# A change to a kernel

A Trainium2 kernel in raw Bass. Each change is traced through the code before it is run; then its result is given, and at the end why.

## The inputs

From the reference program:

~~~python
D_MODEL = 1024
BATCH = 1
SEQ = 2048
DEPTH = 1
D_MIX = D_MODEL
NORM_EPS = 1e-6
GLA_HEADS = 4
GLA_DK = 64
GLA_DV = 128
GLA_KW = GLA_HEADS * GLA_DK
GLA_VW = GLA_HEADS * GLA_DV
GLA_GATE_RANK = 16
GLA_TAU = 16.0
GLA_CHUNK = 64
RWKV_HEAD = 64
RWKV_W = D_MIX - GLA_VW
RWKV_HEADS = RWKV_W // RWKV_HEAD
RWKV_DECAY_RANK = 64
RWKV_A_RANK = 64
RWKV_GN_EPS = 64e-5
GLA_SPLITS = (GLA_KW, GLA_KW, GLA_VW, GLA_GATE_RANK, GLA_VW)
RWKV_SHIFT_SPLITS = (RWKV_W, RWKV_W, RWKV_W, RWKV_DECAY_RANK, RWKV_A_RANK)
GLA_IN = sum(GLA_SPLITS)
RWKV_SHIFT_W = sum(RWKV_SHIFT_SPLITS)
RWKV_IN = RWKV_SHIFT_W + RWKV_W
IN_WIDTH = GLA_IN + RWKV_IN
GRID_W = 64
CTX_LEN = 256
N_MIXERS = 3
MIX_SHORTCONV = 0
MIX_HYENA = 1
MIX_ATTN = 2
CONV_W = 3
EPS = 1e-6
HY_ORDER = 2
HY_EMB = 33
HY_BANDS = (HY_EMB - 1) // 2
HY_FILTER_HIDDEN = 64
HY_FAST_DECAY = 0.3
HY_SLOW_DECAY = 1.5
HY_TARGET = 1e-2
HEAD_DIM = 128
N_Q_HEADS = D_MODEL // HEAD_DIM
N_KV_HEADS = 2
AXIS_DIM = HEAD_DIM // 2
def setup_inputs(seed=0):
    out = dict(first_inputs(seed))
    for name, value in second_inputs(seed + 1).items():
        if name != "x":
            out[name + "_2"] = value
    return out
def setup_inputs(seed=0):
    import zlib
    import numpy as np
    out = dict(_drawn_inputs(seed))
    spreads = {}
    factors = {'gla_gate_bias': 3.004,
     'rwkv_w_up': 3.572,
     'rwkv_a0': 3.399,
     'rwkv_k_k': 2.676,
     'rwkv_ln_w': 2.889,
     'rwkv_ln_b': 6.505,
     'ada_b_2': 3.568,
     'norm_g_2': 4.091}
    for name, (base, spread) in spreads.items():
        noise = np.random.default_rng([zlib.crc32(name.encode()), seed]).standard_normal(out[name].shape)
        drawn = base * np.exp(spread * noise) if base else spread * noise
        out[name] = jnp.asarray(drawn.astype(out[name].dtype))
    for name, factor in factors.items():
        out[name] = (out[name] * factor).astype(out[name].dtype)
    return out
~~~

## The kernel

This version passes the check below. Parts that the changes do not touch are left out, as marked.

~~~python
from contextlib import ExitStack
import numpy as np
import concourse.bass as bass
from concourse import mybir
F32 = mybir.dt.float32
U32 = mybir.dt.uint32
ALU = mybir.AluOpType
ACT = mybir.ActivationFunctionType
AX = mybir.AxisListType
P = 128
T = 2048
D = 1024
KD = D // P
TT = T // P
EARLY = 4
# ... lines 16 to 18 left out
C = 64
# ... lines 20 to 46 left out
def semaphores(nc, ctx, names):
    return {name: ctx.enter_context(nc.semaphore(f"{ctx.name}_{name}")) for name in names}
# ... lines 49 to 55 left out
def sb(nc, ctx, name, shape, dt=F32):
    return ctx.enter_context(nc.sbuf_tensor(f"{ctx.name}_{name}", shape, dt))
def sb_end(nc, ctx, name, shape, dt=F32):
    return ctx.enter_context(nc.sbuf_tensor(f"{ctx.name}_{name}", shape, dt, side="right"))
def wait_for(engine, semaphore, value):
    if not isinstance(value, int) or value > 0:
        engine.wait_ge(semaphore, value)
def rwkv(nc, k, cols_buf, x, norm_w_col, c_col, w_in, w_up, a_up, cols, mu_lora_col, mT):
# ... lines 64 to 67 left out
    with Phase("rw") as ctx:
        s = semaphores(nc, ctx, [
            "small", "first", "c_col", "ones", "silu", "derived", "x0", "x1", "x2", "x3", "xsq", "xvar", "xsd", "rstd", "scaled", "scaled_a", "x_turned", "h", "h_hi", "h_lo",
            "hs0", "hs1", "hs2", "hs3", "w0", "w1", "w2", "w_hi", "w_lo", "job",
# ... lines 72 to 78 left out
        wraw, w_lo, w_hi = [[whole[:, i * D:(i + 1) * D].rearrange("p (kb n) -> p kb n", n=P) for i in range(3)] for whole in (cols_buf.w, cols_buf.w_lo, cols_buf.w_hi)]
# ... lines 80 to 109 left out
        qp, gt, hh = [sb(nc, ctx, n, [P, 2, 2, 64]) for n in ("Qp", "GT", "H")]
# ... lines 111 to 119 left out
        STRAIGHT, ACROSS = 5, 4
# ... lines 121 to 131 left out
        job, before = {}, []
# ... lines 133 to 158 left out
        def ahead_at(n):
# ... lines 160 to 163 left out
            return [whole[:, at] for whole in (cols_buf.w, cols_buf.w_hi, cols_buf.w_lo)]
        with nc.Block() as block:
            @block.tensor
            def _(pe):
# ... lines 168 to 186 left out
                def product(i, name, parts):
                    q, n = i // HP, windex[(i, name)]
                    if parts[0] == 0:
                        begin((name, i))
                        pe.wait_ge(s["w_lo"], n + 1)
                    psum = bank[RB[job[(name, i)] % 2]]
                    hi, lo = w_hi[n % 3], w_lo[n % 3]
# ... lines 194 to 246 left out
                def turn(j):
# ... lines 248 to 256 left out
                    for n, src in enumerate((PR[i % 2][:, blk, 0, :], BB[i % 2][:, bs], KT[i % 2][:, bs], V[i % 2][:, bs])):
                        mm = nc.tensor.transpose(bank[7][:, n * P:(n + 1) * P], src, k.ident[:])
                    mm.then_inc(s["tr"], 1)
                def scores(f):
# ... lines 261 to 264 left out
                    for jj in range(2):
                        blk = 2 * (f % 2) + jj
                        for m, src in enumerate((BB[i % 2], KT[i % 2])):
                            for h, c in quads:
                                o = jj * 256 + m * P
                                mm = nc.tensor.matmul(bank[1 + h][heads2[c], o:o + P], src[heads2[h], blk * P + c * C:blk * P + c * C + C],
# ... lines 271 to 448 left out
            def _(sp):
                def load(n):
# ... lines 451 to 454 left out
                    if n >= 3:
                        former, of = order[n - 3]
                        sp.wait_ge(s["job"], job[(of, former)] + 1)
# ... lines 458 to 480 left out
                sp.dma_start(k.mask_sb[:], k.mask_in[:, 0:k.same_at]).then_inc(s["first"], 16)
# ... lines 482 to 707 left out
            def _(dve):
# ... lines 709 to 880 left out
                def keep_level(g, l):
# ... lines 882 to 885 left out
                    src = bank[STRAIGHT][:, 0:256].rearrange("p (j a t) -> p j a t", j=2, a=2)[:, :, which, :]
                    nc.vector.tensor_tensor(dst, dst, src, ALU.add).then_inc(s["t"], 1)
                    if l == LEVELS - 1:
                        dst = inv[g % 2][:, 2:4, 1, :]
                        src = bank[STRAIGHT][:, 384:512].rearrange("p (j t) -> p j t", j=2)
                    else:
                        dst = inv[g % 2][:, 2:4, :, :]
                        src = far_update.rearrange("p a (j t) -> p j a t", t=C)
                    nc.vector.tensor_tensor(dst, dst, src, ALU.add).then_inc(s["t"], 1)
# ... lines 895 to 927 left out
                nc.vector.tensor_tensor(w_lo[0], wraw[0], w_hi[0].bitcast(F32), ALU.subtract).then_inc(s["w_lo"], 1)
# ... lines 929 to 987 left out
            def _(pool):
                lm = mk("levels").rearrange("p (l t) -> p l t", t=C)
                def split_lo(n):
# ... lines 991 to 993 left out
                    nc.gpsimd.tensor_tensor(w_lo[n % 3], wraw[n % 3], w_hi[n % 3].bitcast(F32), ALU.subtract).then_inc(s["w_lo"], 1)
# ... lines 995 to 1031 left out
                pool.wait_ge(s["w_lo"], 1)
# ... lines 1033 to 1051 left out
def gla(nc, k, cols_buf, w_in, gate_up, gate_bias_col, norm_col, mT, ada_w, ada_b, w_next):
# ... lines 1053 to 1055 left out
    with Phase("gl") as ctx:
        s = semaphores(nc, ctx, [
            "wl", "par", "wl_hi", "wl_lo", "w_v", "w_k", "w_q", "w_g0", "w_g1", "w_hi", "w_lo", "h0", "h1", "h_hi", "h_lo", "job",
# ... lines 1059 to 1065 left out
        for at, n, width in ((0, "v", 2 * P), (2 * D, "k", P)):
            b_raw[n], b_lo[n], b_hi[n] = [whole[:, at:at + KD * width].rearrange("p (kb n) -> p kb n", n=width) for whole in (cols_buf.w, cols_buf.w_lo, cols_buf.w_hi)]
# ... lines 1068 to 1099 left out
        job, before = {}, []
# ... lines 1101 to 1111 left out
        with nc.Block() as block:
            @block.tensor
            def _(pe):
# ... lines 1115 to 1124 left out
                def weights_ready(n):
                    if n >= READY:
                        pe.wait_ge(s["w_lo"], n - READY + 1)
# ... lines 1128 to 1323 left out
            def _(act):
# ... lines 1325 to 1334 left out
                def next_hi(i, kbs=range(4)):
                    act.wait_ge(next_w[i], 16)
                    for kb in kbs:
# ... lines 1338 to 1457 left out
            def _(dve):
                go = Line(dve, s["chain_v"])
                def low_w(n):
                    dve.wait_ge(s["w_hi"], n - READY + 1)
                    name = blocks[n % NB]
                    nc.vector.tensor_tensor(b_lo[name], b_raw[name], b_hi[name].bitcast(F32), ALU.subtract).then_inc(s["w_lo"], 1)
# ... lines 1464 to 1470 left out
                def next_lo(i, kbs=range(4)):
                    for kb in kbs:
# ... lines 1473 to 1569 left out
                        low_w(NB)
                    if u == NU - 1:
                        next_lo(1)
                    log_sigmoid(u, 0)
                    if u + 1 < NU:
                        for p in range(4):
                            low_h(u + 1, p)
                    if u == Q - 1:
                        low_w(NB + 1)
                    if u == NU - 1:
                        keep_scores(u)
                        states(u)
                    log_sigmoid(u, 1)
                c = NU - 1
                tokens_lo(0)
                next_lo(0, (0, 1))
                dve.wait_ge(s["lsg"], 2 * NU)
                combine(c)
                next_lo(0, (2, 3))
                tokens_lo(1)
        meet(nc, s)
def each_step(engine, step, early=None):
    early = early if early is not None else [False]
# ... lines 1593 to 1604 stand in the diff
def is_tile(t):
    return not isinstance(t, int) or 0 <= t < TT
class Columns:
    def __init__(self, nc, ctx):
        sb_end(nc, ctx, "to_64_bytes", [P, 8])
        with Phase("plain") as plain:
            self.x = sb_end(nc, plain, "columns", [P, 2, 4 * D])
        self.lo, self.hi = [sb_end(nc, ctx, n, [P, 2, 4 * D], mybir.dt.float32r) for n in ("columns_lo", "columns_hi")]
    def weights(self, nc, ctx):
        with Phase("plain") as plain:
            self.w = sb_end(nc, plain, "weights", [P, 3 * D])
        self.w_lo, self.w_hi = [sb_end(nc, ctx, n, [P, 3 * D], mybir.dt.float32r) for n in ("weights_lo", "weights_hi")]
        self.v = self.w[:, 0:2 * D].rearrange("p (kb n) -> p kb n", n=2 * P)
        self.k = self.w[:, 2 * D:3 * D].rearrange("p (kb n) -> p kb n", n=P)
        self.tokens, self.tokens_hi, self.tokens_lo = [[whole[:, i * D:(i + 1) * D].rearrange("p (kb t) -> p kb t", t=P) for i in range(2)]
                                                       for whole in (self.w, self.w_hi, self.w_lo)]
        self.out_hi, self.out_lo = [whole[:].rearrange("p i (kb n) -> p (i kb) n", n=D) for whole in (self.hi, self.lo)]
    def output_passes(self, nc, psum, t, kb, b, first, last):
        n = slice(b * 512, (b + 1) * 512)
        nc.tensor.matmul(psum, self.tokens_lo[t][:, kb, :], self.out_hi[:, kb, n], start=first, stop=False)
        nc.tensor.matmul(psum, self.tokens_hi[t][:, kb, :], self.out_lo[:, kb, n], start=False, stop=False)
        if last:
            return nc.tensor.matmul(psum, self.tokens_hi[t][:, kb, :], self.out_hi[:, kb, n], start=False, stop=False)
class Ahead:
    def __init__(self, nc, ctx, w_in):
        F32R = mybir.dt.float32r
        shapes = [("hT", [P, KD, T]), ("differences", [P, 2, KD // 2, 512])]
        with Phase("plain") as plain:
            self.plain, self.diff = [sb(nc, plain, n, shape) for n, shape in shapes]
# ... lines 1634 to 1636 left out
def out_product(nc, k, mT, w, resid, gate_row, norm_row, scale_row, shift_row, store, turn_dst, g_col, cols_dram, final, ahead=None, cols_buf=None):
# ... lines 1638 to 1642 left out
    with Phase("op" if first else "oq") as ctx:
        names = ["w0", "w1", "w2", "w3", "w_hi", "w_lo", "rows", "m0", "m1", "m_hi", "m_lo", "x0", "x1", "y", "y_read", "lat", "sq", "var", "sd", "rstd",
                 "sq2", "var2", "sd2", "rstd2", "scaled", "cols", "cols_turned", "shift", "gain", "gain_row", "h", "turned", "kept", "st_lat0", "st_lat1",
                 "next_w", "differences"]
# ... lines 1647 to 1660 left out
        if first:
            w_hi, w_lo = cols_buf.out_hi, cols_buf.out_lo
        else:
            w_hi, w_lo = [sb(nc, ctx, n, [P, KD, D], F32R) for n in ("w_hi", "w_lo")]
# ... lines 1665 to 1683 left out
        split_ahead = lambda t: isinstance(t, int) and t < THERE
# ... lines 1685 to 1688 left out
        hidden = ahead.plain if first else None
        quarter = lambda c: (slice(None), slice(c % 2 * 4, c % 2 * 4 + 4), half(c // 2))
        loaded = (s["w0"], s["w1"], s["w2"], s["w3"])
        with nc.Block() as block:
            @block.sync
            def _(sp):
                if first:
                    sp.dma_start(x[:, 0, :], resid[at(0), :]).then_inc(x_in[0], 16)
                else:
# ... lines 1698 to 1701 left out
                    for c in range(2, 4):
                        if c == 3:
                            sp.wait_ge(s["w_lo"], 1)
                        sp.dma_start(raw[c], wv[quarter(c)]).then_inc(loaded[c], 16)
                if first:
# ... lines 1707 to 1709 left out
                    sp.dma_start(ahead.w_raw[:], ahead.w_next).then_inc(s["next_w"], 16)
# ... lines 1711 to 1738 left out
                for i in range(2):
                    sp.wait_ge(st_lat[i], 16 * TT // 2)
                    if not first:
                        sp.wait_ge(st_h[i], 16 * TT // 2)
            @block.tensor
            def _(pe):
                def product(t, odd, b):
# ... lines 1746 to 1748 left out
                    for kb in range(KD):
                        psum = bank[2 * odd + b][:]
                        if not first and isinstance(t, int) and t == 0 and kb % 4 == 0:
                            pe.wait_ge(s["w_lo"], 2 * b + kb // 4 + 1)
                        nc.tensor.matmul(psum, m_lo[odd][:, kb, :], w_hi[:, kb, half(b)], start=(kb == 0), stop=False)
                        nc.tensor.matmul(psum, m_hi[odd][:, kb, :], w_lo[:, kb, half(b)], start=False, stop=False)
                        mm = nc.tensor.matmul(psum, m_hi[odd][:, kb, :], w_hi[:, kb, half(b)], start=False, stop=(kb == KD - 1))
                    mm.then_inc(s["y"], 1)
                def step(t, odd, pair):
# ... lines 1758 to 1762 left out
                    if first and isinstance(t, int) and t == 1:
# ... lines 1764 to 1769 left out
                    if is_tile(t - 2):
                        if isinstance(t, int) and t == 2:
# ... lines 1772 to 1833 left out
            def _(dve):
# ... lines 1835 to 1841 left out
                    nc.vector.reciprocal(stat[:, odd, c + 3:c + 4], stat[:, odd, c + 2:c + 3]).then_inc(rstd, 1)
                    dve.wait_ge(rstd, t + 1)
                def keep(t):
                    for b in range(2):
                        dve.wait_ge(s["turned"], 2 * t + b + 1)
                        if first:
                            for j in range(4):
                                kb = 4 * b + j
                                ins = nc.vector.tensor_scalar(hidden[:, kb, at(t)], bank[4 + b][:, j * P:(j + 1) * P],
                                                              gain[:, kb:kb + 1], shift[:, kb:kb + 1], ALU.mult, ALU.add)
                        else:
                            wait_for(dve, s["quarters"], t)
                            ins = nc.vector.tensor_copy(hT2[:, 4 * b:4 * b + 4, :], bank[4 + b][:].rearrange("p (k t) -> p k t", t=P))
                        ins.then_inc(s["kept"], 1)
                def softmax(t, odd, pair):
                    dve.wait_ge(s["logit"], t + 1)
                    nc.vector.tensor_reduce(ls[:, odd, 2:3], bank[6][:, 0:NE], AX.X, ALU.max).then_inc(s["largest"], 1)
                    dve.wait_ge(s["largest"], t + 1)
                    nc.vector.tensor_scalar(ls[:, odd, 0:1], ls[:, odd, 2:3], -1.0, None, ALU.mult).then_inc(s["less"], 1)
                    dve.wait_ge(s["exp"], t + 1)
                    nc.vector.reciprocal(ls[:, odd, 3:4], ls[:, odd, 1:2]).then_inc(s["sum"], 1)
                    dve.wait_ge(s["sum"], t + 1)
                    nc.vector.tensor_scalar(turn_dst[:, odd, :].rearrange("p t e -> p (t e)")[:, bass.ds(pair * NE, NE)], lg[:, odd, :], ls[:, odd, 3:4], None, ALU.mult).then_inc(s["aff"], 1)
# ... lines 1865 to 1873 stand in the diff
                    nc.vector.tensor_tensor(b12, b22, b12, ALU.subtract).then_inc(s["differences"], 1)
                    nc.vector.tensor_tensor(t2, b22, t1, ALU.subtract).then_inc(s["differences"], 1)
                for c in () if first else range(4):
                    dve.wait_ge(s["w_hi"], c + 1)
                    nc.vector.tensor_tensor(w_lo[quarter(c)], raw[c], w_hi[quarter(c)].bitcast(F32), ALU.subtract).then_inc(s["w_lo"], 1)
                    if c == 0:
                        split(0, 0)
                if not first:
                    split(1, 1)
                    dve.wait_ge(s["w_lo"], 4)
                dve.wait_ge(s["rows"], ROWS)
                if not first:
                    nc.vector.scalar_tensor_tensor(row_g[:], row_g[:], 1.0, gated[:], ALU.add, ALU.mult).then_inc(s["gain_row"], 1)
                    dve.wait_ge(s["gain_row"], 1)
                def step(t, odd, pair):
                    if is_tile(t + 1) and not is_first(t):
                        split(t + 1, 1 - odd)
                    if first and isinstance(t, int) and t == 2:
                        dve.wait_ge(s["cols_turned"], 1)
                        nc.vector.tensor_copy(shift[:], bank[7][:, 0:KD]).then_inc(s["shift"], 1)
                        dve.wait_ge(s["shift"], 1)
                        nc.vector.scalar_tensor_tensor(gain[:], bank[7][:, KD:2 * KD], 1.0, g_sb[:], ALU.add, ALU.mult).then_inc(s["gain"], 1)
                        dve.wait_ge(s["gain"], 1)
                    for b in range(2):
                        if is_tile(t):
                            if b == 0:
                                dve.wait_ge(x_in[odd], pair * 16 + 16)
                            dve.wait_ge(s["y"], 2 * t + b + 1)
                            if first:
                                nc.vector.tensor_tensor(x[:, odd, half(b)], x[:, odd, half(b)], bank[2 * odd + b][:], ALU.add).then_inc(s["y_read"], 1)
                            else:
                                wait_for(dve, s["lat"], t)
                                nc.vector.tensor_tensor(gated[:, half(b)], bank[2 * odd + b][:], row_a[:, half(b)], ALU.mult).then_inc(s["y_read"], 1)
                        if b == 0:
                            if is_tile(t - 2):
                                keep(t - 2)
                            if not first and is_tile(t - 3):
                                softmax(t - 3, 1 - odd, pair - 2 + odd)
                    if is_tile(t):
                        if not first:
                            dve.wait_ge(s["y_read"], 2 * t + 2)
                            nc.vector.tensor_tensor(x[:, odd, :], x[:, odd, :], gated[:], ALU.add).then_inc(s["lat"], 1)
                    if is_tile(t):
                        inverse_root(t, odd, 0, s["sq"], s["var"], s["sd"], s["rstd"])
                        if first:
                            nc.vector.scalar_tensor_tensor(x[:, odd, :], x[:, odd, :], stat[:, odd, 3:4], row_a[:], ALU.mult, ALU.mult).then_inc(s["lat"], 1)
                            inverse_root(t, odd, 4, s["sq2"], s["var2"], s["sd2"], s["rstd2"])
# ... lines 1921 to 1928 stand in the diff
                            nc.vector.scalar_tensor_tensor(h[:, odd, :], x[:, odd, :], stat[:, odd, 3:4], row_g[:], ALU.mult, ALU.mult).then_inc(s["scaled"], 1)
                            dve.wait_ge(s["scaled"], t + 1)
                            nc.vector.tensor_tensor(h[:, odd, :], h[:, odd, :], row_s[:], ALU.add).then_inc(s["h"], 1)
                each_step(dve, step, early)
        meet(nc, s)
def short_conv(nc, k, ahead, w_in, conv_col, zT):
    wv = w_in.rearrange("(kb p) n -> p kb n", p=P)
    F32R = mybir.dt.float32r
    H, HALF = KD // 2, T // 2
    PAIRS, GROUPS = KD // 2, 2
    UNITS = GROUPS * PAIRS * 3
# ... lines 1940 to 1946 stand in the diff
        s = semaphores(nc, ctx, ["raw", "par", "w_hi", "w_sum", "w_lo", "t_hi", "t_sum", "t_lo", "u", "p1", "c11", "c22", "ended", "chain_v", "conv", "stored"])
        t_hi = sb(nc, ctx, "tokens_hi", [P, 7, H, QT], F32R)
# ... lines 1949 to 1954 stand in the diff
        gv = sb(nc, ctx, "gated", [P, 2, HALF + 3])
        acc = sb(nc, ctx, "conv", [P, 2, HALF + 1])
        um = sb(nc, ctx, "u", [P, QT])
        tmp = sb(nc, ctx, "part", [P, QT])
        cw = sb(nc, ctx, "conv_cols", [P, KD * 3])
        last_gv = sb(nc, ctx, "last_gated", [P, PAIRS, 2, 2])
        last_u = sb(nc, ctx, "last_u", [P, PAIRS, 2])
        bank = k.bank
        raw = ahead.w_raw
        def parts(n):
            return n // (3 * PAIRS), n // 3 % PAIRS, n % 3
        def of_tokens(both, diff, fourth, g, piece):
            a = g * HALF
            where = {B11: (0, a), T3: (0, a + QT), B21: (H, a), B22: (H, a + QT)}
            if piece in where:
                kb, at = where[piece]
                return both[:, kb:kb + H, at:at + QT]
            return fourth[:] if piece == T4 else diff[:, 0 if piece == T1 else 1, :, :]
        def tokens(g, piece):
            return of_tokens(ahead.plain, ahead.diff, t4, g, piece)
        def tokens_lo(g, piece):
            return of_tokens(ahead.lo, ahead.diff_lo, t4_lo, g, piece)
# ... lines 1977 to 1982 stand in the diff
        with nc.Block() as block:
            @block.sync
            def _(sp):
                sp.dma_start(cw[:].rearrange("p (b c) -> p b c", c=3), conv_col.rearrange("b p c -> p b c")).then_inc(s["par"], 16)
                def store(n):
                    g, c, _ = parts(n)
                    sp.wait_ge(s["ended"], n + 1)
                    cols, of = (slice(0, HALF - 1), slice(1, HALF)) if g == 0 else (slice(HALF - 1, T), slice(0, HALF + 1))
                    sp.dma_start(zT[2 * c:2 * c + 2, :, cols].rearrange("b p t -> p b t"), acc[:, :, of]).then_inc(s["stored"], 16)
# ... lines 1992 to 1998 stand in the diff
                sp.wait_ge(s["par"], 16)
                sp.wait_ge(s["stored"], 16 * GROUPS * PAIRS)
            @block.tensor
            def _(pe):
                for n in range(UNITS):
                    g, c, i = parts(n)
                    for at in range(7):
                        psum = x(n, BANK_OF[at])[:]
                        more = at >= 4
                        pe.wait_ge(s["t_lo"], 7 * g + at + 1)
                        pe.wait_ge(s["w_lo"], 7 * n + LO_ORDER.index(at) + 1)
                        if at == 0 and n >= 2:
                            pe.wait_ge(s["ended"], n - 1)
                            if parts(n - 2)[2] == 0:
                                pe.wait_ge(s["c11"], (n - 2) // 3 + 1)
                        if at == 4:
                            pe.wait_ge(s["p1"], n + 1)
                        if at >= 5:
                            pe.wait_ge(s["c22"], 2 * n + at - 4)
                        hi, lo = t_hi[:, at], tokens_lo(g, at)
                        for kb in range(H):
                            nc.tensor.matmul(psum, w_lo[:, at, kb, :], hi[:, kb, :], start=(kb == 0 and not more), stop=False, skip_group_check=more)
                            nc.tensor.matmul(psum, w_hi[:, at, kb, :], lo[:, kb, :], start=False, stop=False, skip_group_check=more)
                            mm = nc.tensor.matmul(psum, w_hi[:, at, kb, :], hi[:, kb, :], start=False, stop=(kb == H - 1), skip_group_check=more)
                        mm.then_inc(s["u"], 1)
            @block.scalar
            def _(act):
                def weights_hi(n, piece):
# ... lines 2027 to 2033 stand in the diff
                    nc.scalar.activation(w_hi[:, piece], src, ACT.Copy).then_inc(s["w_hi"], 1)
                def turned_hi(g, piece):
                    if g:
                        act.wait_ge(s["u"], 7 * (UNITS // 2 - 1) + piece + 1)
                        if piece in (T1, T3, T2, T4):
                            act.wait_ge(s["t_sum"], 2 + (T1, T3, T2, T4).index(piece))
                    elif piece == T4:
                        act.wait_ge(s["t_sum"], 1)
                    nc.scalar.activation(t_hi[:, piece], tokens(g, piece), ACT.Copy).then_inc(s["t_hi"], 1)
                def keep_p1(n):
                    act.wait_ge(s["u"], 7 * n + 1)
                    wait_for(act, s["ended"], n)
                    nc.scalar.activation(um[:], x(n, 0)[:], ACT.Copy).then_inc(s["p1"], 1)
                def keep_c11(n):
                    act.wait_ge(s["u"], 7 * n + 5)
                    wait_for(act, s["conv"], 6 * (n // 3))
                    nc.scalar.activation(gv[:, 0, 2:2 + QT], x(n, 0)[:], ACT.Copy).then_inc(s["c11"], 1)
                for piece in range(7):
                    if piece == S4:
                        keep_p1(0)
                    weights_hi(0, piece)
                    turned_hi(0, piece)
                for n in range(UNITS):
                    switch, more = n == UNITS // 2 - 1, n + 1 < UNITS
                    if n:
                        weights_hi(n, S4)
                        if n == UNITS // 2:
                            turned_hi(1, B22)
                        keep_p1(n)
                    for piece in (A11, S1, S3, S2):
                        if switch:
                            turned_hi(1, piece)
                        if more:
                            weights_hi(n + 1, piece)
                    if n % 3 == 0:
                        keep_c11(n)
                    for piece in (A12, A22):
                        if more:
                            weights_hi(n + 1, piece)
                        if switch:
                            turned_hi(1, piece)
            @block.vector
# ... lines 2076 to 2095 stand in the diff
                    if g:
                        dve.wait_ge(s["u"], 7 * (UNITS // 2 - 1) + piece + 1)
                        dve.wait_ge(s["t_sum"], 1 + (T1, T3, T2, T4).index(piece))
                    nc.vector.tensor_tensor(tokens(g, piece), tokens(g, one), tokens(g, other), ALU.subtract).then_inc(s["t_sum"], 1)
                def turned_lo(g, piece):
                    dve.wait_ge(s["t_hi"], 7 * g + piece + 1)
                    wait_for(dve, s["t_sum"], {B11: 2 * g, T1: 4 * g, T3: 0, T2: 1 + 4 * g, B21: 1 + 4 * g, T4: 0, B22: 4 * g}[piece])
                    nc.vector.tensor_tensor(tokens_lo(g, piece), tokens(g, piece), t_hi[:, piece].bitcast(F32), ALU.subtract).then_inc(s["t_lo"], 1)
                def target(n, f, th):
                    if parts(n)[2] == 2:
                        return acc[:, f, 1 + th * QT:1 + (th + 1) * QT]
                    return gv[:, f, 2 + th * QT:2 + (th + 1) * QT]
                def save_u(n, f):
                    g, c, i = parts(n)
                    if g == 0 and i == 2:
                        go.put(nc.vector.tensor_copy(last_u[:, c, f:f + 1], tmp[:, QT - 1:QT]))
                def middle(n):
                    dve.wait_ge(s["u"], 7 * n + 4)
                    dve.wait_ge(s["p1"], n + 1)
                    go(nc.vector.tensor_tensor(um[:], um[:], x(n, 1)[:], ALU.add))
                    dst = target(n, 1, 1)
                    first = parts(n)[2] == 0
                    part = dst if first else tmp[:]
                    go(nc.vector.tensor_tensor(part, um[:], x(n, 2)[:], ALU.add), s["c22"])
                    go(nc.vector.tensor_tensor(part, part, x(n, 3)[:], ALU.add), s["c22"])
                    if not first:
                        save_u(n, 1)
                        go(nc.vector.tensor_tensor(dst, dst, tmp[:], ALU.mult))
# ... lines 2124 to 2133 left out
                    if parts(n)[2] == 0:
                        go(nc.vector.tensor_tensor(dst, um[:], x(n, m)[:], ALU.add), signal)
                        return
                    go(nc.vector.tensor_tensor(tmp[:], um[:], x(n, m)[:], ALU.add))
                    if f == 0:
                        save_u(n, 0)
                    go(nc.vector.tensor_tensor(dst, dst, tmp[:], ALU.mult), signal)
                def convolve(n):
                    g, c, _ = parts(n)
                    if g == 0:
                        go.put(nc.vector.tensor_copy(last_gv[:, c], gv[:, :, HALF:HALF + 2]))
                    else:
                        go(nc.vector.tensor_copy(gv[:, :, 0:2], last_gv[:, c]))
                    wait_for(dve, s["stored"], 16 * (n // 3))
                    tap = lambda f, m: cw[:, (2 * c + f) * 3 + m:(2 * c + f) * 3 + m + 1]
                    for f in range(2):
                        nc.vector.tensor_scalar(acc[:, f, :], gv[:, f, 0:HALF + 1], tap(f, 0), None, ALU.mult).then_inc(s["conv"], 1)
                    for m in (1, 2):
                        for f in range(2):
                            dve.wait_ge(s["conv"], 6 * (n // 3) + 2 * m + f - 1)
                            nc.vector.scalar_tensor_tensor(acc[:, f, :], gv[:, f, m:HALF + 1 + m], tap(f, m), acc[:, f, :], ALU.mult, ALU.add).then_inc(s["conv"], 1)
                    dve.wait_ge(s["conv"], 6 * (n // 3) + 6)
                    if g:
# ... lines 2157 to 2210 stand in the diff
                        turned_lo(1, T3)
                    corner(n)
                    if more:
                        weights_lo(n + 1, A12)
                    rest(n, 1, 2)
                    if more:
                        weights_lo(n + 1, A22)
                    if switch:
                        turned_sum(1, T4)
                rest(UNITS - 1, 0, 3, s["ended"])
        meet(nc, s)
def choose(nc, k, aff, made, scratch, marks, beside):
    HIGH, LOW = 8, 7
    F32R = mybir.dt.float32r
    BF16 = mybir.dt.bfloat16
    with Phase("ch") as ctx:
        s = semaphores(nc, ctx, ["consts", "chain_v", "spread", "counted", "summed", "listed", "before", "placed", "turned", "rounded", "candidates", "counted_act"])
        same = sb(nc, ctx, "same_expert", [P, 2 * P])
        same_r = sb(nc, ctx, "same_expert_rounded", [P, P], F32R)
        seg, hi, key, gt, eq, gs, qs, pick = [scratch[:, n // 4, n % 4 * 256:n % 4 * 256 + 256] for n in range(8)]
        bits = sb(nc, ctx, "bits", [P, 256], U32)
        junk = marks[:].rearrange("p a b -> p (a b)").bitcast(BF16)
        ones = sb(nc, ctx, "ones", [P, 256])
        rest = sb(nc, ctx, "gate_rest", [P, TT, NE])
        step3 = sb(nc, ctx, "steps", [P, 3])
# ... lines 2236 to 2248 left out
        with nc.Block() as block:
# ... lines 2250 to 2254 left out
            def _(act):
                for r in range(HIGH + LOW):
                    act.wait_ge(s["candidates"], r + 1)
                    with nc.allow_low_precision(reason="a sum of 256 signs is a whole number up to 256 and exact"):
# ... lines 2259 to 2261 left out
            def _(dve):
# ... lines 2263 to 2266 left out
                def parts(r):
                    if r == 0:
                        dve.wait_ge(made.s["consts"], 16)
                        for n in range(2):
                            go.put(nc.vector.tensor_copy(part(n), made.place[:].rearrange("p (t n) -> p t n", n=2)[:, :, n:n + 1].to_broadcast([P, TT, NE])))
# ... lines 2272 to 2368 left out
class Choice:
    def __init__(self, nc, ctx, k, s, idx_all, gate_all):
        self.nc, self.k, self.s = nc, k, s
        self.at = sb(nc, ctx, "place_in_list", [P, TT, NE])
        self.place = sb(nc, ctx, "tile_and_row", [P, 2 * TT])
        self.parts = sb(nc, ctx, "token_parts", [P, TT, NE, 5], mybir.dt.bfloat16)
        self.count = sb(nc, ctx, "one_to_256", [P, CAP], mybir.dt.bfloat16)
        self.hot = sb(nc, ctx, "one_hot", [P, TT, CAP], mybir.dt.bfloat16)
        self.at_now = sb(nc, ctx, "place_now", [P, TT])
        self.parts_now = sb(nc, ctx, "parts_now", [P, TT, 5], mybir.dt.bfloat16)
# ... lines 2379 to 2389 left out
    def multiply(self, pe, e):
        nc, s = self.nc, self.s
        for h in range(2):
            for t in range(TT):
                if h == 0:
                    pe.wait_ge(s["hot"], e * TT + t + 1)
                mm = nc.tensor.matmul(self.listed[:, h, :], self.hot[:, t, h * P:(h + 1) * P], self.parts_now[:, t, :], start=(t == 0), stop=(t == TT - 1))
# ... lines 2397 to 2402 left out
    def first(self, dve):
# ... lines 2404 to 2406 left out
        for t in range(TT):
            self.mark(dve, t)
        self.keep(dve, 0)
def experts(nc, k, wg, wu, wd, aff, idx_all, gate_all, out):
# ... lines 2411 to 2413 left out
    CH, LOADED, SPLIT, W = 12, 4, 6, KD * 256
    F32R = mybir.dt.float32r
    with Phase("ex") as ctx:
# ... lines 2417 to 2423 left out
        w_lo = [sb(nc, ctx, f"w_lo{i}", [P, W], F32R) for i in range(SPLIT)]
# ... lines 2425 to 2430 left out
        hid = sb(nc, ctx, "hidden", [P, 2, CAP])
# ... lines 2432 to 2440 left out
        def load(sp, e, c):
# ... lines 2442 to 2444 left out
            if c < 8:
                src = views[c % 2][e, :, :, (c // 2) * 256:(c // 2 + 1) * 256]
                dst = dst.rearrange("p (kb f) -> p kb f", f=256)
            else:
                dst = dst.rearrange("p (kb d) -> p kb d", d=D)
                src = dv[:, bass.ds(e * KD + (c - 8) * 2, 2), :]
            sp.dma_start(dst, src).then_inc(loads[c % LOADED], 16)
# ... lines 2452 to 2454 left out
        def split_lo(dve, e, c):
            dve.wait_ge(s["hi"], e * CH + c + 1)
            nc.vector.tensor_tensor(w_lo[c % SPLIT][:], raw[:, c % LOADED, :], w_hi[c % SPLIT][:].bitcast(F32), ALU.subtract).then_inc(s["lo"], 1)
# ... lines 2458 to 2474 left out
        class Beside:
            def sync(self, sp):
                sp.dma_start(made.place[:], k.mask_in[:, k.row_at:k.row_at + 2 * TT]).then_inc(s["consts"], 16)
# ... lines 2478 to 2486 left out
        with nc.Block() as block:
# ... lines 2488 to 2531 left out
            def _(pe):
# ... lines 2533 to 2539 left out
                def turn(e, last):
                    pe.wait_ge(s["x_lo"], e * 4 + 4)
                    for f in range(KD):
# ... lines 2543 to 2548 left out
                        for half in range(2):
# ... lines 2550 to 2552 left out
                            for kb in range(KD):
                                o = kb * 256 + (f % 2) * P
                                mm = passes(bank[2 * (f % 2) + half][:, 0:CAP], w_hi[c % SPLIT][:, o:o + P], w_lo[c % SPLIT][:, o:o + P],
# ... lines 2556 to 2564 left out
                    for f in range(KD):
# ... lines 2566 to 2569 left out
                        for h in range(2):
                            hs = slice(h * P, (h + 1) * P)
                            for b in range(2):
                                o = (f % 2) * D + b * 512
                                mm = passes(bank[4 + 2 * h + b][:], h_hi[:, f, hs], h_lo[:, f, hs], w_hi[c % SPLIT][:, o:o + 512],
                                            w_lo[c % SPLIT][:, o:o + 512], f == 0, f == KD - 1)
# ... lines 2576 to 2581 left out
            def _(act):
                def keep(n, at, src):
                    nc.scalar.activation(x_hi[at], src, ACT.Copy).then_inc(s["x_hi"], 1)
                def first(n, at, src):
                    act.wait_ge(s["turned"], n + 1)
                    keep(n, at, src)
# ... lines 2588 to 2590 left out
                def turn(e, last):
# ... lines 2592 to 2603 left out
                    if not last:
                        def following(n, at, src):
                            act.wait_ge(s["turned"], e * 4 + 5 + n)
                            keep(n, at, src)
# ... lines 2608 to 2615 left out
            def _(dve):
                dve.wait_ge(s["row"], 16)
                def keep(n, at, src):
                    nc.vector.tensor_tensor(x_lo[at], src, x_hi[at].bitcast(F32), ALU.subtract).then_inc(s["x_lo"], 1)
                def first(n, at, src):
                    dve.wait_ge(s["x_hi"], n + 1)
                    keep(n, at, src)
# ... lines 2623 to 2628 left out
                def turn(e, last):
# ... lines 2630 to 2648 left out
                    if not last:
                        def following(n, at, src):
                            dve.wait_ge(s["x_hi"], e * 4 + 5 + n)
                            keep(n, at, src)
# ... lines 2653 to 2669 left out
def mask_constants():
# ... lines 2671 to 2673 left out
    s2, t2 = s % C, i[None, :C]
    def merge(b):
        return ((s2 // (2 * b) == t2 // (2 * b)) & (s2 // b % 2 == 0) & (t2 // b % 2 == 1)).astype(np.float32)
    parts = {
        "ident": s == t, "head_ones": (s // 64) == (t // 64), "head_ind": (s // 64) == i[None, :2], "reset": (np.arange(QT)[None, :] % C > 0) & (s >= 0), "inclusive": (s <= t) & same,
        "scores": np.concatenate([s2 < t2, s2 <= t2, s2 < t2, s2 <= t2], 1),
        "halves": s2 == t2,
        "levels": np.concatenate([merge(1 << l) for l in range(LEVELS + 1)], 1),
        "fold": s % 32 == i[None, :NE], "same_expert": s % NE == t % NE, "earlier": (s % NE == t % NE) & (s // NE < t // NE),
        "tile_and_row": np.where(np.arange(2 * TT)[None, :] % 2 == 0, (np.arange(2 * TT)[None, :] // 2 % 8 * 2 + np.arange(2 * TT)[None, :] // 16) * P, s),
# ... lines 2684 to 2691 left out
def hybrid_conv_moe(nc, x, norm_w_col, w_in, gate_up, gate_bias_col, gla_norm_col, mu_lora_col, w_up, a_up,
# ... lines 2693 to 2708 left out
    with Phase("mixers") as top:
        k.mask_sb = sb(nc, top, "masks", [P, width])
        k.mask = lambda name: k.mask_sb[:, place[name][0]:place[name][0] + place[name][1]]
        k.ident = k.mask_sb[:, 0:P]
# ... lines 2713 to 2721 left out
        hidden = top.enter_context(Phase("hidden"))
        ahead = Ahead(nc, hidden, sc_w_in[0])
        row = lambda n: k.ada_dram[n // 3:n // 3 + 1, n % 3 * D:n % 3 * D + D]
        out_product(nc, k, mT, w_out[0], x[0], None, final_norm, None, None, lat, None, norm_g_col, k.ada_dram[0:1, 0:2 * D].rearrange("o (b p) -> (o b) p", p=P), True, ahead, cols_buf=cols_buf)
        weights.close()
        columns.close()
        short_conv(nc, k, ahead, sc_w_in[0], sc_conv_col, zT)
    with Phase("moe") as top:
        mask2 = sb(nc, top, "ident2", [P, P])
        aff = sb(nc, top, "affinity", [P, 2, TT // 2, NE])
# ... lines 2732 to 2771 left out
~~~

## The check

Each version is built for the chip and then run in the instruction-level simulator with its race detector on. The run must end, and the outputs must be finite and agree with the reference within bounds. A version can fail by a data race, a semaphore race, a deadlock, NaN or inf, wrong values, a read of memory that it has not written, or a refusal by the build. The simulator fills memory that was never written with NaN and refuses most reads of bytes that still belong to an earlier tile.

## Change 1, to the kernel above

~~~diff
--- before.py
+++ after.py
@@ -1593,12 +1593,12 @@
     early[0] = True
     for t in range(4):
         step(t, t % 2, t // 2)
-    for a, b in ((2, EARLY // 2 + 1), (EARLY // 2 + 1, TT // 2 - 1)):
+    for a, b in ((2, EARLY // 2 + 1), (EARLY // 2 + 1, TT // 2 - 3)):
         with engine.Fori(a, b) as pair:
             for odd in range(2):
                 step(pair * 2 + odd, odd, pair)
         early[0] = False
-    for t in range(TT - 2, TT + 3):
+    for t in range(TT - 6, TT + 3):
         step(t, t % 2, t // 2)
 def is_first(t):
     return isinstance(t, int) and t == 0
@@ -1865,9 +1865,9 @@
                 if not first:
                     nc.vector.memset(router[:, :, NE:32], 0.0).then_inc(s["pad"], 1)
                 def differences(n):
-                    of = lambda kbs, first_token: hidden[:, kbs, first_token + n * 256:first_token + n * 256 + 256]
+                    of = lambda kbs, first_token: hidden[:, kbs, first_token + n * P:first_token + n * P + P]
                     b11, b12, b22 = of(slice(0, 4), 0), of(slice(0, 4), QT), of(slice(4, 8), QT)
-                    t1, t2 = [ahead.diff[:, m, :, n * 256:n * 256 + 256] for m in range(2)]
+                    t1, t2 = [ahead.diff[:, m, :, n * P:n * P + P] for m in range(2)]
                     dve.wait_ge(s["kept"], 16)
                     nc.vector.tensor_tensor(t1, b12, b11, ALU.subtract).then_inc(s["differences"], 1)
                     dve.wait_ge(s["differences"], 3 * n + 1)
@@ -1921,8 +1921,8 @@
                         wait_for(dve, s["turned"], 2 * t - 2)
                         if first:
                             nc.vector.tensor_scalar(h[:, odd, :], x[:, odd, :], stat[:, odd, 7:8], None, ALU.mult).then_inc(s["h"], 1)
-                            if isinstance(t, int) and TT - 2 <= t < TT:
-                                differences(t - TT + 2)
+                            if isinstance(t, int) and TT - 6 <= t < TT - 2:
+                                differences(t - TT + 6)
                         else:
                             if is_tile(t - 2):
                                 dve.wait_ge(st_h[odd], pair * 16)
@@ -1940,7 +1940,7 @@
     A11, S1, S3, S2, A12, A22, S4 = range(7)
     B11, T1, T3, T2, B21, T4, B22 = range(7)
     BANK_OF = (0, 3, 2, 1, 0, 2, 3)
-    LO_ORDER = (A11, S3, S1, A12, A22, S2, S4)
+    LO_ORDER = (A11, S3, S1, S2, A12, A22, S4)
     SUM_ORDER = (S1, S3, S2, S4)
     AT = (D, 2 * D, 0)
     with Phase("sc") as ctx:
@@ -1949,6 +1949,7 @@
         with Phase("plain") as plain:
             t4 = sb(nc, plain, "difference", [P, H, QT])
             w_sum = sb(nc, plain, "w_sums", [P, 7, H, P])
+        s4_raw = k.mask_sb[:, 0:H * P].rearrange("p (kb f) -> p kb f", f=P)
         t4_lo = sb(nc, ctx, "difference_lo", [P, H, QT], F32R)
         w_lo = sb(nc, ctx, "w_lo", [P, 7, H, P], F32R)
         w_hi = sb(nc, ctx, "w_hi", [P, 7, H, P], F32R)
@@ -1977,6 +1978,8 @@
         def a_raw(piece):
             kb, f = {A11: (0, 0), A12: (H, 0), A22: (H, P)}[piece]
             return raw[:, kb:kb + H, f:f + P]
+        def sum_of(piece):
+            return s4_raw if piece == S4 else w_sum[:, piece]
         a21 = raw[:, 0:H, P:2 * P]
         def x(n, m):
             return bank[4 * (n % 2) + m]
@@ -1992,7 +1995,7 @@
                 for n in range(1, UNITS + 1):
                     if n < UNITS:
                         _, c, i = parts(n)
-                        sp.wait_ge(s["w_lo"], 7 * n)
+                        sp.wait_ge(s["w_lo"], 7 * n - 1)
                         sp.dma_start(raw[:], wv[:, :, AT[i] + c * 2 * P:AT[i] + (c + 1) * 2 * P]).then_inc(s["raw"], 16)
                     if n % 3 == 0:
                         store(n - 1)
@@ -2027,7 +2030,7 @@
                     wait_for(act, s["u"], 7 * (n - 1) + piece + 1)
                     if piece in SUM_ORDER:
                         act.wait_ge(s["w_sum"], 4 * n + SUM_ORDER.index(piece) + 1)
-                        src = w_sum[:, piece]
+                        src = sum_of(piece)
                     else:
                         wait_for(act, s["raw"], 16 * n)
                         src = a_raw(piece)
@@ -2076,20 +2079,21 @@
             def _(dve):
                 go = Line(dve, s["chain_v"])
                 def weights_sum(n, piece):
-                    wait_for(dve, s["u"], 7 * (n - 1) + piece + 1)
+                    if piece != S4:
+                        wait_for(dve, s["u"], 7 * (n - 1) + piece + 1)
                     wait_for(dve, s["raw"], 16 * n)
                     one, other, op = {S1: (a21, a_raw(A22), ALU.add), S3: (a_raw(A11), a21, ALU.subtract),
                                       S2: (w_sum[:, S1], a_raw(A11), ALU.subtract), S4: (a_raw(A12), w_sum[:, S2], ALU.subtract)}[piece]
                     if piece in (S2, S4):
                         dve.wait_ge(s["w_sum"], 4 * n + SUM_ORDER.index(piece))
-                    nc.vector.tensor_tensor(w_sum[:, piece], one, other, op).then_inc(s["w_sum"], 1)
+                    nc.vector.tensor_tensor(sum_of(piece), one, other, op).then_inc(s["w_sum"], 1)
                 def weights_lo(n, piece):
                     dve.wait_ge(s["w_hi"], 7 * n + piece + 1)
                     if piece == S1:
                         dve.wait_ge(s["w_sum"], 4 * n + 3)
                     if piece == S2:
                         dve.wait_ge(s["w_sum"], 4 * n + 4)
-                    src = w_sum[:, piece] if piece in SUM_ORDER else a_raw(piece)
+                    src = sum_of(piece) if piece in SUM_ORDER else a_raw(piece)
                     nc.vector.tensor_tensor(w_lo[:, piece], src, w_hi[:, piece].bitcast(F32), ALU.subtract).then_inc(s["w_lo"], 1)
                 def turned_sum(g, piece):
                     one, other = {T1: (T3, B11), T3: (B22, T3), T2: (B22, T1), T4: (B21, T2)}[piece]
@@ -2157,54 +2161,61 @@
                         go(nc.vector.tensor_tensor(acc[:, :, 0:1], acc[:, :, 0:1], last_u[:, c, :].rearrange("p (f o) -> p f o", o=1), ALU.mult))
                 for at in ((0, 2), (HALF + 2, HALF + 3)):
                     go.put(nc.vector.memset(gv[:, :, at[0]:at[1]], 0.0))
-                for piece in (S1, S3, S2):
-                    if piece == S3:
-                        weights_lo(0, A11)
-                        turned_lo(0, B11)
+                weights_sum(0, S1)
+                weights_lo(0, A11)
+                turned_lo(0, B11)
+                for piece in (S3, S2, S4):
                     weights_sum(0, piece)
                 weights_lo(0, S3)
                 weights_lo(0, S1)
                 turned_lo(0, T1)
                 turned_lo(0, T3)
+                weights_lo(0, S2)
                 turned_sum(0, T4)
+                turned_lo(0, T2)
                 weights_lo(0, A12)
+                turned_lo(0, B21)
                 weights_lo(0, A22)
-                weights_sum(0, S4)
-                weights_lo(0, S2)
-                turned_lo(0, T2)
-                turned_lo(0, B21)
                 turned_lo(0, T4)
-                weights_lo(0, S4)
-                turned_lo(0, B22)
                 dve.wait_ge(s["par"], 16)
                 go.settle()
                 for n in range(UNITS):
-                    switch, more = n == UNITS // 2 - 1, n + 1 < UNITS
+                    switch, more, i = n == UNITS // 2 - 1, n + 1 < UNITS, n % 3
+                    def ahead_of_middle():
+                        weights_lo(n + 1, A11)
+                        weights_sum(n + 1, S1)
+                        weights_sum(n + 1, S3)
+                        weights_lo(n + 1, S3)
+                    if n == 0:
+                        middle(0)
+                    weights_lo(n, S4)
+                    if n == 0:
+                        turned_lo(0, B22)
+                    if n == UNITS // 2:
+                        turned_lo(1, T2)
                     if n:
-                        weights_sum(n, S4)
-                        weights_lo(n, S2)
-                        if n == UNITS // 2:
-                            turned_lo(1, T2)
                         rest(n - 1, 0, 3, s["ended"])
-                        weights_lo(n, S4)
-                        if n == UNITS // 2:
-                            for piece in (B21, T4, B22):
-                                turned_lo(1, piece)
-                    if n % 3 == 2:
+                    if n == UNITS // 2:
+                        for piece in (B21, T4, B22):
+                            turned_lo(1, piece)
+                    if i == 2:
                         convolve(n)
                     if switch:
                         turned_sum(1, T1)
                         turned_sum(1, T3)
+                    if more and i < 2:
+                        ahead_of_middle()
+                    if n:
+                        middle(n)
+                    if more and i == 2:
+                        ahead_of_middle()
+                    if switch:
                         turned_lo(1, B11)
                     if more:
-                        weights_lo(n + 1, A11)
-                        weights_sum(n + 1, S1)
-                        weights_sum(n + 1, S3)
-                        weights_lo(n + 1, S3)
-                    middle(n)
-                    if more:
                         weights_sum(n + 1, S2)
+                        weights_sum(n + 1, S4)
                         weights_lo(n + 1, S1)
+                        weights_lo(n + 1, S2)
                     if switch:
                         turned_sum(1, T2)
                         turned_lo(1, T1)
~~~

### Trace

1. The hunks in order:
   - `each_step`: the second Fori now ends at TT//2-3 = 5, and the static tail starts at t = 10.
   - `differences(n)`: slices of P = 128 tokens instead of 256. It is called for t = 10..13 with n = 0..3, and the semaphore `differences` reaches 12 instead of 6.
   - `LO_ORDER`: S2 moves to fourth place.
   - `s4_raw`: a view of `k.mask_sb[:, 0:512]`. `sum_of` sends S4 there.
   - SP: the raw reload waits for `w_lo` 7n-1 instead of 7n.
   - Act: `weights_hi` reads through `sum_of`.
   - DVE: `weights_sum` drops the `u` wait for S4. `weights_lo` reads through `sum_of`.
   - DVE prologue and unit loop: reordered. `middle(0)` leads, `weights_sum(n + 1, S4)` and `weights_lo(n + 1, S2)` move into trip n, and a helper `ahead_of_middle` appears.

2. `each_step` coverage: static 0..3, pair 2 (tiles 4, 5), pairs 3 and 4 (tiles 6..9), static 10..18. Every step runs once. Unprinted step bodies may test integer t; nothing is claimed about them.

3. Does `differences(0)` at t = 10 read tiles not yet kept? It waits for `kept` 16, which is two per tile for tiles 0..7, tokens 0..1023. `keep(8)` has already been issued in step 10, so the wait ends. n = 3 touches tokens 384..511 and 896..1023, and columns 384..511 of `diff`. Later `keep` calls write tokens from 1024 on. Within one n, `differences` 3n+1 covers t1 before b12 is rewritten and t2 reads t1.

4. `s4_raw`: H*P = 512 columns. `ident`, `head_ones` and `reset` alone make `mask_sb` wider than that, and it belongs to the phase "mixers", still open. No printed line of `short_conv` reads `k.ident` or a mask. It is SBUF in F32, legal for both engines. The write `weights_sum(n, S4)` precedes Act's read through `act.wait_ge(s["w_sum"], 4 * n + SUM_ORDER.index(piece) + 1)`, which is 4n+4.

5. Is the next write to `s4_raw` ordered after its readers? DVE's `weights_lo(n, S4)` waits for `w_hi` 7n+7, so Act has read it. `weights_sum(n+1, S4)` then waits for `w_sum` 4(n+1)+3, signalled by the S2 sum issued after `weights_lo(n, S4)`. The Trainium skill gives VectorE a strict FIFO queue, and a wait on a later instruction's completion stands between the two. No fault found here.

6. Raw reload at 7n-1: this counts through A22 of unit n-1. The sum S4, which reads A12, is issued before that, and Act's A11, A12 and A22 reads precede the matching lo through `w_hi`. Only S4's lo is left uncounted, and it reads `s4_raw`.

7. Does the DVE lo order match `LO_ORDER`? Unit 0: A11, S3, S1, S2, A12, A22, then S4 after `middle(0)`. Unit 1: trip 0 gives A11, S3, S1, S2, A12, A22, and trip 1 gives S4. They match. The token order for g = 0 is B11, T1, T3, T2, B21, T4, B22, which also matches PE's 7g+at+1.

8. Start-up: `middle(0)` waits for `u` 4 and `p1` 1. PE needs `w_lo` 4 and `t_lo` 4 for its first four products, all issued earlier. Act's `keep_p1(0)` stands before `weights_hi(0, S4)`. Act's `turned_hi(0, T4)` needs `t_sum` 1. `turned_sum(0, T4)` comes after `weights_lo(0, S2)`, which needs `w_hi` 4, and Act supplies that earlier. Start-up runs.

9. An ordinary trip, n = 1: `weights_lo(1, S4)` needs `w_hi` 14. Act waits for `u` 7 and `w_sum` 8, both supplied in trip 0. `rest(0, ...)` gives `ended` 1, and Act then does `keep_p1(1)`. `ahead_of_middle` needs `u` up to 10, which does not need `middle(1)`. Sums S2 and S4 of unit 2 follow, then lo S1 and lo S2 with `w_hi` 16 and 18. Act's loop has no token work here, so it reaches 18.

10. The switch trip: UNITS = 2*4*3 = 24, so switch holds at n = 11, where i = 2. Act runs `for piece in (A11, S1, S3, S2):` with `turned_hi(1, piece)` before `weights_hi(n + 1, piece)`. Before this loop `w_hi` is 84 (units 0..11). After A11, S1 and S3 it is 87.

11. At piece S2 = 3 Act first calls `turned_hi(1, 3)`, and 3 is T2. The line `act.wait_ge(s["t_sum"], 2 + (T1, T3, T2, T4).index(piece))` waits for 4. Only `turned_sum` raises `t_sum`: T4 of g = 0 gives 1, `turned_sum(1, T1)` gives 2, `turned_sum(1, T3)` gives 3. The fourth must come from `turned_sum(1, T2)`.

12. Where does DVE stand? In trip 11 it issues the T1 and T3 sums, `middle(11)`, `ahead_of_middle` (`w_hi` 85 and 87, available), `turned_lo(1, B11)`, sums S2 and S4 of unit 12, `weights_lo(12, S1)` (86), and then the new `weights_lo(n + 1, S2)`. That waits for `w_hi` 7*12+3+1 = 88. Only after it comes `if switch: turned_sum(1, T2)`.

13. The cycle: Act holds at `t_sum` 4 before issuing the activation that makes `w_hi` 88, and DVE holds at `w_hi` 88 before issuing the subtraction that makes `t_sum` 4. Could something else raise either count? `w_hi` has its only increment in `weights_hi` on Act, and `t_sum` its only one in `turned_sum` on DVE. Formerly unit 12's S2 lo was issued in trip 12, after `turned_sum(1, T2)`, so the old order had no cycle.

14. Remaining trips: the placement for n = 12 (`turned_lo(1, T2)` and then B21, T4, B22) keeps the `t_lo` order, but trip 12 is never reached.

15. The buffer and order checks above show no earlier fault. The stop in trip 11 holds on every schedule, since it depends only on program order within Act and DVE. The forecast is a deadlock between Act and DVE at the switch of token halves.

Verdict before the run: it deadlocks (chance of passing: 3 in 100).

### Result

The version deadlocked.

~~~text
DeadlockException: Deadlock detected!
simulate(): machine quiescent with 6 timeline(s) still parked — deadlock:
  Core 0: DVE waits for ACT, ACT waits for DVE.
  The program has branches, so an instruction said to be still to come may never run.
  Core 0: DVE is stuck at I-26106 (EventSemaphore, just before kernel.py:2097): sc_w_hi (Sem150) is 87 and must be >= 88. ACT I-25127 (Activation, kernel.py:2037) would add 1, but comes 2 instructions after I-25124, where ACT is stuck; 80 more instructions would add to it.
  Core 0: ACT is stuck at I-25124 (Activation, kernel.py:2045): sc_t_sum (Sem146) is 3 and must be >= 4. DVE I-26110 (TensorTensor, kernel.py:2103) would add 1, but comes 3 instructions after I-26106, where DVE is stuck; 1 more instruction would add to it.
  Core 0: PE is stuck at I-23595 (EventSemaphore, just before kernel.py:2023): sc_t_lo (Sem145) is 8 and must be >= 9. DVE I-26113 (TensorTensor, kernel.py:2107) would add 1, but comes 5 instructions after I-26106, where DVE is stuck; 5 more instructions would add to it.
  Core 0: SP is stuck at I-22318 (DMACopy, kernel.py:1994): sc_ended (Sem140) is 11 and must be >= 12. DVE I-26140 (TensorTensor, kernel.py:2144) would add 1, but comes 21 instructions after I-26106, where DVE is stuck; 12 more instructions would add to it.
  Core 0: PL is stuck at I-26790 (EventSemaphore, just after kernel.py:51): barrier_Pool_Activation_PE_DVE_SP_gather (Sem96) is 0 and must be >= 4. SP I-26787 (Drain, just after kernel.py:1994) would add 1, but comes 18 instructions after I-22318, where SP is stuck; 31 more instructions would add to it.
~~~

## Trying a fix

Steps 10 to 13 found this cycle. DVE's park at `sc_w_hi` 87 of 88 is `weights_lo(12, S2)`; ACT's at `sc_t_sum` 3 of 4 is `turned_hi(1, T2)`. PE, SP and PL wait downstream. The T2 sum must precede S2's lo.

~~~diff
--- before.py
+++ after.py
@@ -2216,7 +2216,9 @@
                         weights_sum(n + 1, S4)
                         weights_lo(n + 1, S1)
+                    if switch:
+                        turned_sum(1, T2)
+                    if more:
                         weights_lo(n + 1, S2)
                     if switch:
-                        turned_sum(1, T2)
                         turned_lo(1, T1)
                         turned_lo(1, T3)
~~~

`turned_sum(1, T2)` needs `u` 81, which `middle(11)` already awaited, and `t_sum` 3. It makes `t_sum` 4, so ACT reaches `w_hi` 88. S2's lo still precedes A12's, so `LO_ORDER` holds, and `turned_lo(1, T1)` still follows the T2 sum. Trip 12, which the deadlock hid, traces through: `w_hi` 91 needs `t_sum` 5 and `u` 84, both supplied in trip 11. The remaining risk is in unprinted `rest` and `corner`. Chance of passing: 90 in 100.

The patched version passed the check.

The run met no second fault behind the cycle; the patched version was not run on a chip. The patch cures the fault: every trip that has a next unit keeps the early S2 low part, which in trip 11 alone now follows the T2 sum. Another place to mend is Act's switch trip, with `weights_hi(n + 1, piece)` ahead of `turned_hi(1, piece)` for S2; that order was not run. The other hunks were run only together.

## Why change 1 failed

Act and DVE each take their program in order, and each of the two counts has one producer engine, so two waits that stand ahead of each other's producers never end.

Before the change unit 12's S2 low part was issued in trip 12, and the T2 sum came before it, in trip 11. A chip would hang too: the Trainium skill's page on debugging hangs names unsatisfiable semaphore waits as a cause.

The trace in hindsight. Steps 10 to 13 decided it, and PE's park fits B11 alone having had its low part taken for the second half of the tokens.

Step 2 set aside unprinted step bodies, and step 4 spoke only of printed readers of the mask. The stop in trip 11 shows that the new `each_step` ranges ran through in the first `out_product`, and the start-up of step 8 too. The run of the patched version reported no race on `s4_raw` or on the earlier raw reload, and it completed the later trips that step 14 left open.

To carry over. When a wait is moved a trip earlier on one engine, run by hand the trip where a loop does extra work (here `switch`). Check that the other engine's producing instruction does not stand behind a wait whose own producer the moved wait now delays.
